# A change to a kernel

A Trainium2 kernel in raw Bass. Each change is traced through the code before it is run; then its result is given, and at the end why.

## The inputs

From the reference program:

~~~python
D_MODEL = 1024
BATCH = 1
SEQ = 256
DEPTH = 1
RET_HEADS = 8
RET_HEAD_DIM = 64
RET_WIDTH = RET_HEADS * RET_HEAD_DIM
RET_CHUNK = 128
MLA_HEADS = 8
MLA_NOPE_DIM = 64
MLA_ROPE_DIM = 32
MLA_V_DIM = 64
MLA_Q_RANK = 256
MLA_KV_RANK = 128
MLA_WIDTH = MLA_HEADS * MLA_V_DIM
MIX_WIDTH = RET_WIDTH + MLA_WIDTH
IN_WIDTH = 4 * RET_WIDTH + MLA_Q_RANK + MLA_KV_RANK + MLA_ROPE_DIM
D_FF = 2816
CONV_WIDTH = 3
Q_BLOCK = 128
ROPE_BASE = 10000.0
EPS = 1e-6
ATTN_GROUPS = ((128, 1), (512, 4), (2048, 16))
ATTN_HEADS_PER_GROUP = 8
ATTN_HEAD_DIM = 64
ATTN_BLOCK = 128
N_ATTN_HEADS = len(ATTN_GROUPS) * ATTN_HEADS_PER_GROUP
ATTN_QKV_WIDTH = 3 * N_ATTN_HEADS * ATTN_HEAD_DIM
ATTN_OUT = ATTN_HEADS_PER_GROUP * ATTN_HEAD_DIM
GLA_HEADS = 4
GLA_DK = D_MODEL // 2
GLA_DV = D_MODEL
GLA_HK = GLA_DK // GLA_HEADS
GLA_HV = GLA_DV // GLA_HEADS
GLA_GATE_RANK = 16
GLA_TAU = 16.0
GLA_CHUNK = 64
D_FF_2 = 4 * D_MODEL
N_BRANCHES = 2
D_IN = sum(_IN_SIZES)
def setup_inputs(seed=0):
    out = dict(first_inputs(seed))
    for name, value in second_inputs(seed + 1).items():
        if name != "x":
            out[name + "_2"] = value
    return out
def setup_inputs(seed=0):
    import zlib
    import numpy as np
    out = dict(_drawn_inputs(seed))
    spreads = {}
    factors = {'ret_gn_w': 5.306,
     'mla_q_norm_w': 8.0,
     'mla_kv_norm_w': 8.0,
     'ffn_norm_w': 3.346,
     'conv_b': 6.606,
     'norm1_g_2': 3.893,
     'attn_q_norm_g_2': 8.0,
     'attn_k_norm_g_2': 8.0,
     'gla_gate_bias_2': 4.11,
     'gla_out_norm_g_2': 8.0,
     'branch_gate_bias_2': 4.026,
     'norm2_g_2': 3.252}
    for name, (base, spread) in spreads.items():
        noise = np.random.default_rng([zlib.crc32(name.encode()), seed]).standard_normal(out[name].shape)
        drawn = base * np.exp(spread * noise) if base else spread * noise
        out[name] = __import__('jax').numpy.asarray(drawn.astype(out[name].dtype))
    for name, factor in factors.items():
        out[name] = (out[name] * factor).astype(out[name].dtype)
    return out
~~~

## The kernel

This version passes the check below. Parts that the changes do not touch are left out, as marked.

~~~python
from collections import namedtuple
from contextlib import ExitStack
import numpy as np
import concourse.bass as bass
from concourse import mybir
P = 128
F32 = mybir.dt.float32
F32R = mybir.dt.float32r
I32 = mybir.dt.int32
ALU = mybir.AluOpType
ACT = mybir.ActivationFunctionType
AX = mybir.AxisListType
TOKENS, D = 256, 1024
TT = TOKENS // P
KT = D // P
EPS = 1e-6
RAW, RING = 3, 4
HALF = 1024
RH, RD = 8, 64
RW = RH * RD
# ... lines 21 to 41 left out
for _name, _n in (("attn_norm_w", 8), ("ffn_norm_w", 8), ("norm1_g_2", 8), ("norm2_g_2", 8),
                  ("branch_gate_bias_2", 16), ("ret_gn_w", 4), ("ones", 4), ("mla_q_norm_w", 2), ("mla_kv_norm_w", 1),
# ... lines 44 to 54 left out
C_DIL = C_DECAY + RH * 3 * P
C_LEVEL = C_DIL + 8 * P
C_END = C_LEVEL + (LEVELS + 1) * P
def constants():
# ... lines 59 to 66 left out
    for h in range(RH):
        log_gamma = np.log1p(-(2.0 ** (-5.0 - h)))
        for n, shift in enumerate((0, P, 0)):
            d = shift + i[None, :] - i[:, None]
            at = C_DECAY + (3 * h + n) * P
            t[:, at:at + P] = np.where(d >= 0, np.exp(log_gamma * np.maximum(d, 0)), 0) * RD ** -0.5
# ... lines 73 to 102 left out
def slab_table(w):
    def rows(x, k0, k1, c0, c1):
        return x[k0 * P:k1 * P, c0:c1].rearrange("(k p) c -> p k c", p=P)
    def chunk(x, c0, c1):
        return [(rows(x, k, k + 4, c0, c1), 2 * (c1 - c0), 0) for k in (0, 4)]
# ... lines 108 to 138 left out
SEMAPHORES = (
    "x_in first_x0 first_x1 first_x2 first_x3 first_w0 first_w1 first_w2 act_warm pe_warm ident_in pos_in consts_in vecs_in fw_in gate_up_in levels_in dil_in out_stored "
    "hi_done lo_done mm_done acc_free0 acc_free1 "
# ... lines 142 to 147 left out
    "ret_centred ret_sq ret_y mixed_turned mixed_hi mixed_lo "
# ... lines 149 to 158 left out
def two_blocks_kernel(nc, w, consts, out):
    with ExitStack() as ctx:
        def sb(name, shape, dt=F32):
            return ctx.enter_context(nc.sbuf_tensor(name, shape, dt))
        bank = ctx.enter_context(nc.psum_tensor("bank", [P, 8, 512], F32))
# ... lines 164 to 184 left out
        a_hi, a_lo = a_both[:, 0], a_both[:, 1]
# ... lines 186 to 199 left out
        def column(name, k=0):
            r = VEC[name][0] + k
            return vec[:, r:r + 1]
# ... lines 203 to 214 left out
        decay = area(9408, RH, 3 * P)
        q_pe = area(12480, TT, MH, PE_D)
        ret_w = area(12992, RH, 3 * P)
        ret_out = area(12992, TT, RW)
# ... lines 219 to 225 left out
        rqT = area(21696, RH // 2, TOKENS)
        rkT = area(22720, RH // 2, TOKENS)
# ... lines 228 to 230 left out
        rope_tmp = area(0, 2, RH * RD // 2)
# ... lines 232 to 283 left out
        def turn(dst, src, rows=P):
            return nc.tensor.transpose(dst, src, ident[0:rows, 0:rows])
        block = ctx.enter_context(nc.Block())
        @block.sync
        def _(sp):
            def load_slab(slot, m, dst, src):
                if not isinstance(m, int) or m >= RAW:
                    sp.wait_ge(s.lo_done, m * 2 - 2 * RAW + 2)
                sp.dma_start(dst, src).then_inc(raw_in[slot], 16)
# ... lines 293 to 316 left out
            sp.dma_start(decay, consts[:, C_DECAY:C_DIL].rearrange("p (h c) -> p h c", h=RH)).then_inc(s.consts_in, 16)
            sp.dma_start(gain_row, w.ffn_norm_row.rearrange("(o d) -> o d", o=1).to_broadcast([P, D])).then_inc(s.gain_in, 16)
# ... lines 319 to 338 left out
            sp.dma_start(fw, w.final_norm_w.rearrange("(o d) -> o d", o=1).to_broadcast([P, D])).then_inc(s.fw_in, 16)
# ... lines 340 to 380 left out
        def _(pe):
            def passes(dst, l_hi, l_lo, r_hi, r_lo, start, stop):
                nc.tensor.matmul(dst, l_hi, r_hi, start=start, stop=False)
                nc.tensor.matmul(dst, l_hi, r_lo, start=False, stop=False)
                return nc.tensor.matmul(dst, l_lo, r_hi, start=False, stop=stop)
            LAST = "last"
            def half_rows(n, width, k0, kn, lhs, accs, first, last, ready=None, i=None):
                q = n % RING
                pe.wait_ge(s.lo_done, n + 1 if i is None else i * 12 + n + 1)
                for k in range(kn):
                    if ready:
                        ready(k0 + k)
                    for a in range(TT):
                        for acc, c0, c1 in accs[a]:
                            at = k * width
                            ins = passes(acc, lhs[0][:, k0 + k, a * P:(a + 1) * P], lhs[1][:, k0 + k, a * P:(a + 1) * P],
                                         w_hi[:, q, at + c0:at + c1], w_lo[:, q, at + c0:at + c1],
                                         first and k == 0, last and k == kn - 1)
                ins.then_inc(s.mm_done, 1)
            def last_halves(n, width, ks, kn, lhs, accs, ready=None):
                pe.wait_ge(s.lo_done, n + 2)
                for a in range(TT):
                    for e in range(2):
                        q = (n + e) % RING
                        for k in range(kn):
# ... lines 406 to 408 left out
                            for acc, c0, c1 in accs[a]:
                                at = k * width
                                ins = passes(acc, l_hi, l_lo, w_hi[:, q, at + c0:at + c1], w_lo[:, q, at + c0:at + c1],
# ... lines 412 to 423 left out
            def half_columns(n, kn, c, dst, lhs, i=None, ready=None):
                q = n % RING
                pe.wait_ge(s.lo_done, n + 1 if i is None else i * 12 + n + 1)
                for t in range(c):
                    for k in range(kn):
# ... lines 429 to 432 left out
                        ins = passes(dst[:, t * TOKENS:(t + 1) * TOKENS], wh, wl, lhs[0][:, k, :], lhs[1][:, k, :],
                                     k == 0, k == kn - 1)
                ins.then_inc(s.mm_done, 1)
            def wide_columns(n, acc, i=None, ready=None, src=h_both, ks=range(KT)):
                q = n % RING
                pe.wait_ge(s.lo_done, n + 1 if i is None else i * 12 + n + 1)
                for k in ks:
                    if ready:
                        ready(k)
                    nc.tensor.matmul(acc.rearrange("p (o t) -> p o t", o=2), w_hi[:, q, k * P:(k + 1) * P], src[:, :, k, :],
                                     start=k == 0, stop=False)
                    ins = nc.tensor.matmul(acc[:, 0:TOKENS], w_lo[:, q, k * P:(k + 1) * P], src[:, 0, k, :],
# ... lines 445 to 447 left out
            def turn_x(src, added, banks=(4, 5, 6, 7)):
                for a in range(TT):
                    added(a)
                    for k in range(KT):
                        ins = turn(bank[:, banks[k // 2], k % 2 * TOKENS + a * P:k % 2 * TOKENS + (a + 1) * P],
# ... lines 453 to 455 left out
            def turn_tiles(count, src, done, banks=(4, 5, 6, 7), free=None):
                for k in range(count):
                    b = banks[k // 2]
                    if k % 2 == 0 and free:
                        free(k // 2)
                    for a in range(TT):
                        at = k % 2 * TOKENS + a * P
                        ins = turn(bank[:, b, at:at + P], src(a, k))
                    if k % 2 == 1 or k == count - 1:
                        ins.then_inc(done, 1)
            h, al = (h_hi, h_lo), (a_hi, a_lo)
# ... lines 467 to 477 left out
            turn_tiles(3, lambda a, k: proj[:, a, 2048 + k * P:2176 + k * P], s.latents_turned)
# ... lines 479 to 481 left out
            for a in range(TT):
                for k in range(2):
                    q = (10 + k) % RING
                    ins = passes(bank[:, 6, a * 256:(a + 1) * 256], a_hi[:, k, a * P:(a + 1) * P],
                                 a_lo[:, k, a * P:(a + 1) * P], w_hi[:, q, 512:768], w_lo[:, q, 512:768], k == 0, k == 1)
            ins.then_inc(s.uq_pe_done, 1)
            pe.wait_ge(s.acc_free1, 1)
            for j in range(MH // 2):
                for k in range(2):
                    q = (10 + k) % RING
                    ins = passes(bank[:, 2 + j // 2, j % 2 * TOKENS:(j % 2 + 1) * TOKENS], w_hi[:, q, j * P:(j + 1) * P],
                                 w_lo[:, q, j * P:(j + 1) * P], a_hi[:, k, :], a_lo[:, k, :], k == 0, k == 1)
            ins.then_inc(s.mm_done, 2)
            pe.wait_ge(s.lo_done, 13)
            for j in range(MH // 2):
                q = 12 % RING
                ins = passes(bank[:, 4 + j // 2, j % 2 * TOKENS:(j % 2 + 1) * TOKENS], w_hi[:, q, j * P:(j + 1) * P],
                             w_lo[:, q, j * P:(j + 1) * P], a_hi[:, 2, :], a_lo[:, 2, :], True, True)
# ... lines 500 to 505 left out
            for g in range(2):
                for a in range(TT):
                    turn(bank[:, 2, g * TOKENS + a * P:g * TOKENS + (a + 1) * P],
                         q_pe[:, a, 4 * g:4 * g + 4, :].rearrange("p h c -> p (h c)"))
            for o in range(2):
                for a in range(TT):
                    ins = turn(bank[:, 3, o * TOKENS + a * P:o * TOKENS + (a + 1) * P],
# ... lines 513 to 524 left out
            def fill_units(count):
                for _ in range(count):
# ... lines 527 to 551 left out
            def mla_turn(hd):
# ... lines 553 to 557 left out
                for n in range(3):
                    ins = turn(bank[:, 6, n * P:(n + 1) * P], sT[:, hd // 2 % 2, hd % 2, n * P:(n + 1) * P])
                ins.then_inc(s.mla_turned, 1)
            def mla_value(j):
# ... lines 562 to 570 left out
                for a in range(TT):
                    for e in range(2):
                        at = 32 + 4 * j + 2 * e + a
                        ins = nc.tensor.matmul(bank[e * MV:(e + 1) * MV, 7, TOKENS + a * P:TOKENS + (a + 1) * P],
                                               st[:, at:at + 1].to_broadcast([P, MV]), ident[:], start=True, stop=True)
                ins.then_inc(s.mla_pv, 1)
            def ret_score(j):
# ... lines 578 to 581 left out
                for part in range(2):
                    for e in range(2):
                        r = e * RD
                        q_, k_ = rqT[r:r + RD, j, :], rkT[r:r + RD, j, :]
# ... lines 586 to 594 left out
            for j in range(MH // 2):
                fill_units(2 if j == 0 else 1)
                mla_turn(2 * j)
                if j == 2:
                    pe.wait_ge(s.acc_free1, 4)
                    pe.wait_ge(s.ret_roped, 1)
                    turn_tiles(4, lambda a, k: proj[:, a, k * P:(k + 1) * P], s.ret_q_turned, (2, 3))
# ... lines 602 to 607 left out
                if j == 2:
                    pe.wait_ge(s.ret_qT, 1)
                    pe.wait_ge(s.ret_roped, 2)
                    turn_tiles(4, lambda a, k: proj[:, a, 512 + k * P:640 + k * P], s.ret_k_turned, (2, 3))
                if j == 3:
                    ret_score(1)
                fill_units(1)
                if j == 3:
                    ret_score(2)
                mla_value(j)
                if j + 1 < MH // 2:
                    fill_units(1)
            ret_score(3)
            pe.wait_ge(s.mla_masked, MH)
            for hd in range(RH):
                pe.wait_ge(s.ret_masked, hd + 1)
                v = [proj[:, a, 1024 + hd * RD:1024 + (hd + 1) * RD] for a in range(TT)]
                o = [bank[:, 4 + hd // 4, a * 256 + hd % 4 * RD:a * 256 + (hd % 4 + 1) * RD] for a in range(TT)]
                w_ = ret_w[:, hd, :]
                for n, (a, t) in enumerate(((0, 0), (1, 0), (1, 1))):
                    for e in range(2):
                        q0 = e * P // 2
                        ins = nc.tensor.matmul(o[a][q0:q0 + P // 2], w_[:, n * P + q0:n * P + q0 + P // 2], v[t],
                                               start=t == 0, stop=t == a)
                ins.then_inc(s.ret_o_head, 1)
            pe.wait_ge(s.acc_free0, 5)
            for i in range(8):
                if i < 4:
# ... lines 636 to 647 stand in the diff
                    ins = turn(bank[:, 4 + 2 * a + half, k % 4 * P:(k % 4 + 1) * P], xn[:, a, k * P:(k + 1) * P])
                ins.then_inc(s.x_turned, 1)
            pe.wait_ge(s.lo_done, 32)
            for a in range(TT):
                for k in range(4):
                    q, at = (30 + k // 2) % RING, k % 2 * 512
                    if a == 1 and k == LOW_AT:
                        turn_half(0, 0)
                        turn_half(1, 0)
                    ins = passes(out_bank(C_OUT + 1, a), a_hi[:, k, a * P:(a + 1) * P], a_lo[:, k, a * P:(a + 1) * P],
                                 w_hi[:, q, at:at + 512], w_lo[:, q, at:at + 512], False, k == 3)
                ins.then_inc((s.tile_done, s.mm_done)[a], a + 1)
            turn_half(0, 1)
            def up_part(n, acc, ks):
                q = n % RING
                pe.wait_ge(s.lo_done, n + 1)
                for k in ks:
                    ins = passes(acc[:, 0:TOKENS], w_hi[:, q, k * P:(k + 1) * P], w_lo[:, q, k * P:(k + 1) * P],
                                 h_hi[:, k, :], h_lo[:, k, :], k == 0, k == KT - 1)
                if k == KT - 1:
                    ins.then_inc(s.mm_done, 1)
            def ff1_up(n, e, i=None, j0=None, ready=None):
# ... lines 670 to 674 left out
            down_banks = [[(bank[:, 4 + 2 * a + b, :], 512 * b, 512 * b + 512) for b in range(2)] for a in range(TT)]
            def ff_down(n, at, first, last, act, i=None, lhs=al):
                act()
                for k in range(2):
                    half_rows(n + k, 1024, at + k, 1, lhs, down_banks, first and k == 0, last and k == 1, None, i)
# ... lines 680 to 692 left out
            for a in range(TT):
                ins = nc.tensor.matmul(bank[:, 3, a * P:(a + 1) * P], st[:, 2 + a:3 + a].to_broadcast([P, P]), ident[:],
                                       start=True, stop=True)
            ins.then_inc(s.ffn_row, 1)
            up_part(n1 + 2, bank[:, 2, :], high)
            pe.wait_ge(s.ffn_row_in, 1)
            up_part(n1 + 3, bank[:, 3, :], range(KT))
            for f in range(4):
                if f % 2 == 0:
                    pe.wait_ge(s.ffn_summed, f // 2 + 1)
                up_part(n1 + 4 + f, bank[:, f, :], range(KT))
            pe.wait_ge(s.ffn_scaled, 2)
            ff_down(n1 + 8, 0, True, False, lambda: pe.wait_ge(s.act_lo_done, 1))
            ff1_up(n1 + 10, 0, None, 2, lambda k: pe.wait_ge(s.ffn_lo_done, k // 4 + 1) if k % 4 == 0 else None)
            ff_down(n1 + 14, 2, False, False, lambda: pe.wait_ge(s.act_lo_done, 2))
            with pe.Fori(1, CH1 // 2 - 1) as i:
                ff1_up(n1 + 4, 1, i, 1)
                ff_down(n1 + 8, 0, False, False, lambda: pe.wait_ge(s.act_lo_done, i * 2 + 1), i)
                ff1_up(n1 + 10, 0, i, 2)
                ff_down(n1 + 14, 2, False, False, lambda: pe.wait_ge(s.act_lo_done, i * 2 + 2), i)
            n, last = 2 * M_FF1_LATE, 2 * (CH1 // 2 - 1)
# ... lines 714 to 730 stand in the diff
                pe.wait_ge(s.x_tiles, 2 + a)
                for half in range(2):
                    for k in range(4):
                        ins = turn(bank[:, 4 * a + half, k * P:(k + 1) * P], x[:, a, (4 * half + k) * P:(4 * half + k + 1) * P])
# ... lines 735 to 743 stand in the diff
            pe.wait_ge(s.acc_free1, 5)
# ... lines 745 to 756 stand in the diff
                                     w_hi[:, q, k * 512:(k + 1) * 512], w_lo[:, q, k * 512:(k + 1) * 512], t == 0, t == KT - 1)
                    if a == 1:
                        ins.then_inc(s.mm_done, 1)
            chunk_rows(n2 + 4, C_GLA + 1, 512, h)
            pe.wait_ge(s.acc_free1, 6)
            pe.wait_ge(s.inverse_rms, 2)
            for f in range(2):
                q = (n2 + 8 + f) % RING
                pe.wait_ge(s.lo_done, n2 + 9 + f)
                for k in range(4):
                    ins = passes(bank[0:16, 2, 0:TOKENS], w_hi[:, q, k * 16:(k + 1) * 16], w_lo[:, q, k * 16:(k + 1) * 16],
                                 h_hi[:, 4 * f + k, :], h_lo[:, 4 * f + k, :], f == k == 0, f == 1 and k == 3)
                ins.then_inc(s.mm_done, 1)
            for a in range(TT):
                ins = nc.tensor.matmul(bank[0:16, 3, a * P:(a + 1) * P],
                                       st[:, 8 + a:9 + a].to_broadcast([P, 16]), ident[:], start=True, stop=True)
            ins.then_inc(s.pa_done, 1)
            chunk_rows(n2 + 10, C_GLA + 3, 512, h, halves=(0, 1))
            pe.wait_ge(s.acc_free1, 7)
            pe.wait_ge(s.gate_up_in, 16)
            for hd in range(GH):
# ... lines 778 to 780 left out
            turn_tiles(4, lambda a, k: gqk[:, 0, a, k * P:(k + 1) * P], s.gla_turned, (4, 5))
# ... lines 782 to 784 left out
            turn_tiles(4, lambda a, k: gqk[:, 1, a, k * P:(k + 1) * P], s.gla_turned, (6, 7))
            chunk_rows(n2 + 14, C_GLA + 4, 512, h)
            pe.wait_ge(s.gla_qT, 1)
            for a in range(TT):
                ins = nc.tensor.matmul(bank[:, 4, a * P:(a + 1) * P],
                                       st[:, 8 + a:9 + a].to_broadcast([P, P]), ident[:], start=True, stop=True)
# ... lines 791 to 795 left out
            def turn_heads(t):
# ... lines 797 to 802 left out
                turn_tiles(4, lambda a, k: a_tok[:, t % 3, a, k * P:(k + 1) * P], s.att_turned, (6, 7))
# ... lines 804 to 849 left out
            def fill(parts):
                for _ in range(parts):
# ... lines 852 to 854 left out
                    if part == 0:
# ... lines 856 to 858 left out
                        elif f % 2 == 0 and j >= 2:
                            pe.wait_ge(s.gate_free, j - 1)
                    acc = bank[:, 2 + j % 2, f % 2 * TOKENS:(f % 2 + 1) * TOKENS]
                    for k in (2 * part, 2 * part + 1):
                        wh, wl = w_hi[:, n % RING, k * P:(k + 1) * P], w_lo[:, n % RING, k * P:(k + 1) * P]
                        ins = passes(acc, wh, wl, h_hi[:, k, :], h_lo[:, k, :], k == 0, k == KT - 1)
                    if part == 3:
                        ins.then_inc(s.mm_done, 1)
            def att_score(v):
# ... lines 868 to 871 left out
                elif v >= 2:
# ... lines 873 to 881 left out
            def att_turn(u):
# ... lines 883 to 885 left out
                for b in range(4):
                    ins = turn(bank[:, 6, b * P:(b + 1) * P], p[:, u % 2, b * P:(b + 1) * P])
# ... lines 888 to 903 left out
            for v in range(AH):
# ... lines 905 to 907 left out
                if v + 1 == AH:
                    pe.wait_ge(s.gla_ready, 1)
                    pe.wait_ge(s.att_masked, 2 * AH)
                    turn_tiles(4, lambda a, k: go[:, a, k * P:(k + 1) * P], s.go_turned, (4, 5))
                fill(3)
                if v + 1 == AH:
                    turn_tiles(4, lambda a, k: go[:, a, 512 + k * P:640 + k * P], s.go_turned, (0, 1))
# ... lines 915 to 919 left out
            oa_both, go_both = (a_hi, a_lo), (a_hi[:, 4:12, :], a_lo[:, 4:12, :])
# ... lines 921 to 936 left out
            def turn_last(a):
                pe.wait_ge((s.x_tiles, s.acc_free0)[a], (4, 16)[a])
                for k in range(4):
                    ins = turn(bank[:, 6 + a, k * P:(k + 1) * P], x[:, a, (4 + k) * P:(5 + k) * P])
# ... lines 941 to 943 left out
            turn_tiles(4, lambda a, k: x[:, a, k * P:(k + 1) * P], s.x_turned, (4, 5))
# ... lines 945 to 980 left out
            last_halves(2 * M_END - 2, 1024, (0, 1), 1, h, down_banks)
        @block.scalar
        def _(act):
# ... lines 984 to 988 left out
            def split_hi(n, size, cols, i=None):
# ... lines 990 to 992 left out
                elif half == 0 or n == 3:
                    landed = 16 * (m // RAW + (m % RAW > 0))
                    act.wait_ge(raw_in[m % RAW], landed if i is None else i * 32 + landed)
                if i is not None or n >= RING:
                    act.wait_ge(s.mm_done, n - RING + 1 if i is None else i * 12 + n - RING + 1)
                dst = w_hi[:, n % RING, 0:size]
                if cols:
                    dst = dst.rearrange("p (k c) -> p k c", c=cols // 2)
                nc.scalar.copy(dst, raw_half(m % RAW, half, size, cols)).then_inc(s.hi_done, 1)
            def hi(*ns, i=None):
                for n in ns:
                    _, size, cols = table[n // 2] if n // 2 in table else (None, HALF, ffn_columns(n // 2))
                    split_hi(n, size, cols, i)
            def evacuate(dst, src, c, mm, func=ACT.Copy, rms=None):
                act.wait_ge(s.mm_done, mm)
                if rms is None:
                    ins = nc.scalar.activation(dst, src, func)
                else:
                    for a in range(TT):
                        ins = nc.scalar.activation(dst[:, a], src[:, a], func, scale=st[:, rms + a:rms + a + 1])
                ins.then_inc(acc_free[c % 2], 1)
            def mean_squares():
                for a in range(TT):
# ... lines 1016 to 1028 stand in the diff
            nc.scalar.copy(st[:, 95:96], st[:, 94:95])
            for q in range(4):
                if q > 0:
                    act.wait_ge(first_x[q], 16)
                    for k in (2 * q, 2 * q + 1):
                        ins = nc.scalar.activation(h_hi[:, k, :], xT[:, k, :], ACT.Copy, scale=gain0[:, k:k + 1])
                    ins.then_inc(s.h_hi_done, 1)
                hi(q)
            hi(4, 5)
            act.wait_ge(s.x_in, 16)
            mean_squares()
            hi(6, 7, 8)
            act.wait_ge(s.inverse_rms, 1)
            evacuate(proj[:, :, 2048:2464], pair(0, 416), 0, 4, rms=2)
            act.wait_ge(s.acc_free0, 1)
            for a in range(TT):
                nc.scalar.activation(xn[:, a, 0:QR], proj[:, a, 2048:2304], ACT.Square, scale=QR ** -0.5,
                                     accum_out=st[:, 4 + a:5 + a])
            for a in range(TT):
                ins = nc.scalar.activation(xn[:, a, QR:QR + KVR], proj[:, a, 2304:2432], ACT.Square,
                                           scale=KVR ** -0.5, accum_out=st[:, 6 + a:7 + a])
            ins.then_inc(s.ssq, 1)
# ... lines 1051 to 1053 left out
            turned_hi(a_hi, 0, 3, s.latents_turned, 0,
                      lambda k: column("mla_q_norm_w", k) if k < 2 else column("mla_kv_norm_w"), s.latents_hi)
# ... lines 1056 to 1059 left out
            nc.scalar.activation(st[:, 95:96], column("ones"), ACT.Exp)
# ... lines 1061 to 1091 left out
            def out_hi_mla(j):
                act.wait_ge(s.mla_o, j + 1)
                nc.scalar.copy(a_hi[:, 4 + j, :], o_mla[:, j % 2, :]).then_inc(s.mla_hi, 1)
# ... lines 1095 to 1107 left out
            evacuate(proj[:, :, 1024:1536], pair(7), 7, 20, rms=2)
            inverse_rows(1)
            hi(23)
            out_hi_mla(1)
            mla_weights_back(4)
            act.wait_ge(s.ret_q_turned, 2)
            nc.scalar.copy(flat(rqT), flat(bank[:, 2:4, :])).then_inc(s.ret_qT, 1)
            hi(24)
            mla_weights_back(5)
            weights(3)
            act.wait_ge(s.ret_k_turned, 2)
            nc.scalar.copy(flat(rkT), flat(bank[:, 2:4, :])).then_inc(s.ret_kT, 1)
            inverse_rows(2)
            hi(25)
            out_hi_mla(2)
            mla_weights_back(6)
            hi(26)
            mla_weights_back(7)
            inverse_rows(3)
            evacuate(proj[:, :, 1536:2048], pair(8), 8, 24, ACT.Silu, rms=2)
            out_hi_mla(3)
            hi(27)
# ... lines 1130 to 1136 stand in the diff
                return nc.scalar.activation(squares[:, 2 * a + half, :], x[:, a, cols], ACT.Square, scale=D ** -0.5,
                                            accum_out=st[:, at:at + 1])
            def ffn_hi(a, half):
                act.wait_ge(s.x_turned, 2 * half + a + 1)
                nc.scalar.copy(h_hi[:, 4 * half:4 * half + 4, a * P:(a + 1) * P],
                               bank[:, 4 + 2 * a + half, :].rearrange("p (k t) -> p k t", t=P)).then_inc(s.h_hi_done, 1)
            hi(33)
            act.wait_ge(s.acc_free0, 6)
            half_squares(0, 0)
            half_squares(1, 0)
            ffn_hi(0, 0)
            ffn_hi(1, 0)
            hi(34)
            ffn_hi(0, 1)
            act.wait_ge(s.x_tiles, 1)
            half_squares(0, 1)
            act.wait_ge(s.acc_free1, 5)
            half_squares(1, 1).then_inc(s.ssq, 1)
            ffn_hi(1, 1)
            hi(35, 36)
            act.wait_ge(s.ffn_row, 1)
            nc.scalar.copy(rms_row, bank[:, 3, 0:TOKENS]).then_inc(s.ffn_row_in, 1)
# ... lines 1159 to 1177 left out
            def ff1_chunk(j, e, mm, split1, split2, split3):
# ... lines 1179 to 1191 left out
                nc.scalar.copy(flat(a_hi[:, 2 * e:2 * e + 2, :]), act1[:, e, :]).then_inc(s.act_hi_done, 1)
# ... lines 1193 to 1212 left out
            def act_hi(chunk, e, at):
                act.wait_ge(s.act_ready, chunk + 1)
                nc.scalar.copy(flat(a_hi[:, at:at + 2, :]), act1[:, e, :]).then_inc(s.act_hi_done, 1)
# ... lines 1216 to 1235 left out
            def in2_hi(a, half):
                act.wait_ge(s.x_turned, 4 + 2 * a + half + 1)
                for k in range(4):
                    t = 4 * half + k
                    ins = nc.scalar.activation(h_hi[:, t, a * P:(a + 1) * P], bank[:, 4 * a + half, k * P:(k + 1) * P], ACT.Copy,
                                               scale=column("norm1_g_2", t))
# ... lines 1242 to 1271 left out
            for hd in range(GH):
                ins = nc.scalar.activation(z[:, hd * TOKENS:(hd + 1) * TOKENS],
                                           bank[:, 6 + hd // 2, hd % 2 * TOKENS:(hd % 2 + 1) * TOKENS], ACT.Identity,
                                           bias=column("gla_gate_bias_2", hd))
# ... lines 1276 to 1290 left out
            def heads_out(t):
                nth = t // 3 * 2 + t % 3
                act.wait_ge(s.att_turned, 2 * nth + 2)
                dst = (aqT, akT)[t % 3][:, t // 3 * 4:t // 3 * 4 + 4, :]
                nc.scalar.activation(dst.rearrange("p (b k) t -> p b (k t)", b=2), bank[:, 6:8, :], ACT.Copy,
                                     scale=column(("attn_q_norm_g_2", "attn_k_norm_g_2")[t % 3])).then_inc(s.att_T, 1)
            for t in range(3 * AG + 2):
# ... lines 1298 to 1306 left out
                else:
                    dst = av[:, :, g * 512:g * 512 + 512] if part == 2 else a_tok[:, part]
                    act.wait_ge(s.row_taken, 1)
                    evacuate(dst, pair(C_ATT + t), C_ATT + t, n + 4, rms=12)
# ... lines 1311 to 1333 left out
            def gate(g):
                act.wait_ge(s.gate_free, 2 * g + 2)
                for k in range(4 * g, 4 * g + 4):
                    out_ = gates[k // KT][:, k % KT, :]
                    ins = nc.scalar.activation(out_, out_, ACT.Sigmoid, bias=column("branch_gate_bias_2", k))
# ... lines 1339 to 1344 left out
            def out_hi(a):
                act.wait_ge(s.att_pv, 4 * a + 4)
                nc.scalar.copy(a_hi[:, 0:4, :].rearrange("p k (t o) -> p k t o", o=TT)[:, :, :, a],
# ... lines 1348 to 1364 left out
            turned_hi(a_hi, 4, 4, s.go_turned, 0, lambda k: column("gla_out_norm_g_2", k % 2), s.go_hi)
            turned_hi(a_hi, 8, 4, s.go_turned, 2, lambda k: column("gla_out_norm_g_2", k % 2), s.go_hi, (0, 1))
# ... lines 1367 to 1369 left out
            def mixed_hi(q):
# ... lines 1371 to 1380 left out
            mixed_hi(0)
            hi(n + 10)
            mixed_hi(1)
            hi(n + 11, n + 12, n + 13)
            mixed_hi(2)
            hi(n + 14, n + 15)
            mixed_hi(3)
            hi(*range(n + 16, n + 20))
            hi(n + 20)
            turned_hi(h2_hi, 0, 4, s.x_turned, 8, lambda k: column("norm2_g_2", k), s.h_hi_done)
            hi(n + 21)
            def last_hi(a):
                act.wait_ge(s.x_turned, 11 + a)
                for k in range(4):
                    ins = nc.scalar.activation(h2_hi[:, 4 + k, a * P:(a + 1) * P], bank[:, 6 + a, k * P:(k + 1) * P], ACT.Copy,
                                               scale=column("norm2_g_2", 4 + k))
# ... lines 1397 to 1424 left out
        def _(dve):
# ... lines 1426 to 1430 left out
            def lo(*ns, i=None):
                for n in ns:
                    _, size, cols = table[n // 2] if n // 2 in table else (None, HALF, ffn_columns(n // 2))
                    dve.wait_ge(s.hi_done, n + 1 if i is None else i * 12 + n + 1)
                    dst, h = w_lo[:, n % RING, 0:size], w_hi[:, n % RING, 0:size].bitcast(F32)
                    if cols:
                        dst = dst.rearrange("p (k c) -> p k c", c=cols // 2)
                        h = h.rearrange("p (k c) -> p k c", c=cols // 2)
                    nc.vector.tensor_tensor(dst, raw_half(n // 2 % RAW, n % 2, size, cols), h, ALU.subtract).then_inc(
                        s.lo_done, 1)
            def root_guess(v, src, y, t):
                link(nc.vector.tensor_scalar(v, src, EPS, None, ALU.add))
                link(nc.vector.tensor_scalar(t.bitcast(I32), v.bitcast(I32), 1, None, ALU.arith_shift_right))
                return nc.vector.tensor_scalar(y.bitcast(I32), t.bitcast(I32), -1, ROOT_GUESS, ALU.mult, ALU.add)
            def inverse_root(v, src=None, done=None, count=None):
                n = v.shape[1]
                y, t = newton[:, 0, 0:n], newton[:, 1, 0:n]
                link(root_guess(v, v if src is None else src, y, t))
                for step in range(3):
                    link(nc.vector.scalar_tensor_tensor(t, y, -0.5, v, ALU.mult, ALU.mult))
                    link(nc.vector.tensor_tensor(t, t, y, ALU.mult))
                    ins = nc.vector.scalar_tensor_tensor(y if step < 2 else v, t, 1.5, y, ALU.add, ALU.mult)
                    if step < 2 or done is None:
                        link(ins)
# ... lines 1455 to 1468 stand in the diff
                x1, x2 = t[:, a, :, 0:half], t[:, a, :, half:width]
                cos, sin = [angle[:, f, a, lane:lane + half].rearrange("p (o f) -> p o f", o=1).to_broadcast(
                    [P, heads, half]) for f in range(2)]
                t1, t2 = [rope_tmp[:, f, 0:heads * half].rearrange("p (h f) -> p h f", f=half) for f in range(2)]
                nc.vector.tensor_tensor(t1, x1, sin, ALU.mult)
                nc.vector.tensor_tensor(t2, x2, sin, ALU.mult)
                nc.vector.tensor_tensor(x1, x1, cos, ALU.mult)
                link(nc.vector.tensor_tensor(x2, x2, cos, ALU.mult))
                nc.vector.tensor_tensor(x1, x1, t2, ALU.subtract)
                return nc.vector.tensor_tensor(x2, x2, t1, ALU.add)
            nc.vector.memset(warm, 0.0).then_inc(s.pe_warm, 1)
            nc.vector.memset(st[:, 94:95], 0.0).then_inc(s.act_warm, 1)
            for q in range(4):
                if q == 0:
                    dve.wait_ge(s.first_x0, 16)
                    for k in range(2):
                        ins = nc.vector.tensor_scalar(h_hi[:, k, :], xT[:, k, :], gain0[:, k:k + 1], None, ALU.mult)
                    link(ins)
                else:
                    dve.wait_ge(s.h_hi_done, q)
                for k in (2 * q, 2 * q + 1):
                    ins = nc.vector.scalar_tensor_tensor(h_lo[:, k, :], xT[:, k, :], gain0[:, k:k + 1],
# ... lines 1491 to 1496 left out
            nc.vector.tensor_scalar(column("attn_q_norm_g_2"), column("attn_q_norm_g_2"), -AD ** -0.5, None, ALU.mult)
# ... lines 1498 to 1526 left out
            turned_lo(a_lo, a_hi, 0, 3, s.latents_hi, 0,
                      lambda k: column("mla_q_norm_w", k) if k < 2 else column("mla_kv_norm_w"), s.latents_lo)
# ... lines 1529 to 1534 left out
            nc.vector.tensor_copy(k_slots[:, :, 0::2, :], key_pe.to_broadcast([P, TT, 3, PE_D]))
            lo(12, 13)
            ret_q, ret_k = [proj[:, :, c:c + 512].rearrange("p a (h c) -> p a h c", c=RD) for c in (0, 512)]
# ... lines 1538 to 1542 left out
            link(rotate(ret_q, RH, RD, 0, 0))
            lo(16)
            rotate(ret_q, RH, RD, 0, 1).then_inc(s.ret_roped, 1)
# ... lines 1546 to 1567 left out
            def out_lo_mla(j):
                dve.wait_ge(s.mla_hi, j + 1)
                nc.vector.tensor_tensor(a_lo[:, 4 + j, :], o_mla[:, j % 2, :], a_hi[:, 4 + j, :].bitcast(F32),
# ... lines 1571 to 1582 left out
            link(rotate(ret_k, RH, RD, 0, 0))
# ... lines 1584 to 1590 left out
            rotate(ret_k, RH, RD, 0, 1).then_inc(s.ret_roped, 1)
# ... lines 1592 to 1608 left out
            out_lo_mla(3)
            oh = proj[:, :, 0:512].rearrange("p a (h c) -> p a h c", c=RD)
            mean = st[:, 48:64].rearrange("p (a h o) -> p a h o", a=2, o=1)
            var = st[:, 64:80].rearrange("p (a h o) -> p a h o", a=2, o=1)
            summed = [bank[:, 4 + r, :].rearrange("p (a h c) -> p a h c", a=2, c=RD) for r in range(2)]
            for r in range(2):
                if r == 1:
                    lo(27)
                dve.wait_ge(s.ret_o_head, 4 * r + 4)
                link(nc.vector.tensor_reduce(st[:, 48:64].rearrange("p (a h) -> p a h", a=2)[:, :, 4 * r:4 * r + 4],
                                             summed[r], AX.X, ALU.add))
            link(nc.vector.tensor_scalar(st[:, 48:64], st[:, 48:64], -1.0 / RD, None, ALU.mult))
            for r in range(2):
                ins = nc.vector.tensor_tensor(oh[:, :, 4 * r:4 * r + 4, :], summed[r],
                                              mean[:, :, 4 * r:4 * r + 4].to_broadcast([P, TT, 4, RD]), ALU.add)
            ins.then_inc(s.ret_centred, 1)
            dve.wait_ge(s.ret_centred, 1)
            dve.wait_ge(s.acc_free0, 5)
            nc.vector.tensor_tensor(ret_out, proj[:, :, 0:512], proj[:, :, 1536:2048], ALU.mult)
            dve.wait_ge(s.ret_sq, 1)
            link(nc.vector.tensor_reduce(st[:, 64:80].rearrange("p (a h) -> p a h", a=2),
                                         xn[:, :, 0:512].rearrange("p a (h c) -> p a h c", c=RD), AX.X, ALU.add))
# ... lines 1631 to 1640 stand in the diff
                xc = x[:, :, 512 * (c - first):512 * (c - first) + 512]
                nc.vector.tensor_tensor(xc, pair(c), xc, ALU.add).then_inc(acc_free[c % 2], 1)
            def add_tile(c, first, a, count, done):
                dve.wait_ge((s.tile_done, s.mm_done)[a], count)
                xc = x[:, a, 512 * (c - first):512 * (c - first) + 512]
                nc.vector.tensor_tensor(xc, out_bank(c, a) if first == C_OUT else pair(c)[:, a], xc, ALU.add).then_inc(done, 1)
            def gained(a, half):
                cols = slice(half * 512, half * 512 + 512)
                nc.vector.tensor_tensor(xn[:, a, cols], x[:, a, cols], gain_row[:, cols], ALU.mult).then_inc(s.x_scaled, 1)
            def ffn_lo(a, half):
                dve.wait_ge(s.h_hi_done, 3 + 2 * half + a + 1)
                ks, ts = slice(4 * half, 4 * half + 4), slice(a * P, (a + 1) * P)
                nc.vector.tensor_tensor(h_lo[:, ks, ts], bank[:, 4 + 2 * a + half, :].rearrange("p (k t) -> p k t", t=P),
                                        h_hi[:, ks, ts].bitcast(F32), ALU.subtract).then_inc(s.h_lo_done, 1)
            lo(32)
            dve.wait_ge(s.mm_done, 30)
            nc.vector.tensor_tensor(x[:, :, 0:512], bank[:, 0:2], x[:, :, 0:512], ALU.add).then_inc(s.acc_free0, 1)
            dve.wait_ge(s.gain_in, 16)
            dve.wait_ge(s.acc_free0, 6)
            gained(0, 0)
            gained(1, 0)
            add_tile(C_OUT + 1, C_OUT, 0, 1, s.x_tiles)
# ... lines 1663 to 1678 left out
            def rescale(half):
                nc.vector.tensor_tensor(scaled[:, half].rearrange("p a (k t) -> p a k t", t=P),
                                        bank[:, 4 + half:8:2].rearrange("p a (k t) -> p a k t", t=P),
                                        rows.to_broadcast([P, TT, 4, P]), ALU.mult).then_inc(s.ffn_scaled, 1)
# ... lines 1683 to 1690 left out
            def up_sum(j, e, v):
                if isinstance(j, int) and j < 2:
                    dve.wait_ge(s.mm_done, 2 * M_FF1 + 4 * j + 2 * v + 2)
                    nc.vector.tensor_tensor(up1[:, v, e, :].rearrange("p (f a t) -> p f a t", f=2, a=TT),
                                            bank[:, 2 * v:2 * v + 2, 0:TOKENS].rearrange("p f (a t) -> p f a t", a=TT),
                                            rms_row.rearrange("p (o a t) -> p o a t", o=1, a=TT).to_broadcast([P, 2, TT, P]),
# ... lines 1697 to 1714 left out
            def ff1_chunk(j, e, split1, split2, split3):
# ... lines 1716 to 1725 left out
                nc.vector.tensor_tensor(flat(a_lo[:, 2 * e:2 * e + 2, :]), act1[:, e, :],
                                        flat(a_hi[:, 2 * e:2 * e + 2, :]).bitcast(F32), ALU.subtract).then_inc(
# ... lines 1728 to 1748 left out
            def act_lo(chunk, e, at):
                dve.wait_ge(s.act_hi_done, chunk + 1)
                nc.vector.tensor_tensor(flat(a_lo[:, at:at + 2, :]), act1[:, e, :], flat(a_hi[:, at:at + 2, :]).bitcast(F32),
# ... lines 1752 to 1772 left out
            def add_down(nth, mm, done, inverse_ms=None, tiles=range(TT)):
                for a in tiles:
# ... lines 1775 to 1780 left out
                    ins.then_inc(done, 1)
            def in2_lo(a, half):
                dve.wait_ge(s.h_hi_done, 7 + 2 * a + half + 1)
                for k in range(4):
                    t = 4 * half + k
                    ins = nc.vector.scalar_tensor_tensor(
                        h_lo[:, t, a * P:(a + 1) * P], bank[:, 4 * a + half, k * P:(k + 1) * P], column("norm1_g_2", t),
# ... lines 1788 to 1828 left out
            def level_distance(t):
                b = 2 * P if t == 0 else 2 << (LEVELS - t)
                r, d = [v.rearrange("p (n t) -> p n t", t=b) for v in (run, z)]
                middle = r[:, :, b // 2 - 1:b // 2].to_broadcast([P, GH * TOKENS // b, b // 2])
# ... lines 1833 to 1838 left out
            def over_rms(t):
                dve.wait_ge(s.root_found, 2 * (t // 3) + t % 3 + 1)
                r = st[:, 48:64].rearrange("p (a h o) -> p a h o", a=2, o=1)
                for a in range(TT):
                    v = a_tok[:, t % 3, a, :].rearrange("p (h c) -> p h c", c=AD)
                    ins = nc.vector.tensor_tensor(v, v, r[:, a].to_broadcast([P, AH, AD]), ALU.mult)
                ins.then_inc(s.att_scaled, 1)
            dve.wait_ge(s.levels_in, 16)
            for t in range(3 * AG + 2):
# ... lines 1848 to 1876 left out
                elif 2 <= t <= 9:
                    lv = LEVELS if t == 9 else LEVELS - t + 1
                    mask = levels[:, lv:lv + 1, :].bitcast(I32).to_broadcast([P, 8, P])
# ... lines 1880 to 1887 left out
            def out_lo(a):
                dve.wait_ge(s.oa_hi, a + 1)
                o_hi, o_lo = [v[:, 0:4, :].rearrange("p k (t o) -> p k t o", o=TT)[:, :, :, a] for v in (a_hi, a_lo)]
                nc.vector.tensor_tensor(o_lo, bank[:, 7, :].rearrange("p (k t) -> p k t", k=4), o_hi.bitcast(F32),
                                        ALU.subtract).then_inc(s.oa_lo, 1)
            def gate_scaled(j):
                dve.wait_ge(s.mm_done, 2 * M_GATE + 2 * j + 2)
                nc.vector.tensor_tensor(gates[j // 4][:, j % 4 * 2:j % 4 * 2 + 2, :],
                                        bank[:, 2 + j % 2, :].rearrange("p (k t) -> p k t", k=2),
                                        r_row.rearrange("p (o t) -> p o t", o=1).to_broadcast([P, 2, TOKENS]),
# ... lines 1898 to 1938 left out
            turned_lo(a_lo, a_hi, 4, 4, s.go_hi, 0, lambda k: column("gla_out_norm_g_2", k % 2), s.go_lo)
            turned_lo(a_lo, a_hi, 8, 4, s.go_hi, 2, lambda k: column("gla_out_norm_g_2", k % 2), s.go_lo, (0, 1))
# ... lines 1941 to 1969 left out
            turned_lo(h2_lo, h2_hi, 0, 4, s.h_hi_done, 11, lambda k: column("norm2_g_2", k), s.h_lo_done)
            lo(n + 21)
            add_tile(C_OUT2 + 1, C_OUT2, 0, 3, s.x_tiles)
            def last_lo(a):
                dve.wait_ge(s.h_hi_done, 14 + a)
                for k in range(4):
                    out_ = h2_lo[:, 4 + k, a * P:(a + 1) * P]
                    ins = nc.vector.scalar_tensor_tensor(out_, bank[:, 6 + a, k * P:(k + 1) * P], column("norm2_g_2", 4 + k),
# ... lines 1978 to 2012 left out
def kernel(**inputs):
# ... lines 2014 to 2021 left out
    turned = np.asarray(inputs["x"])[0].T.reshape(KT, P, TOKENS).transpose(1, 0, 2).reshape(P, KT * TOKENS)
# ... lines 2023 to 2026 left out
    laid_out = {"ffn_norm_row": np.asarray(inputs["ffn_norm_w"]).reshape(-1), "w_uq": parted(uq, [0, 2, 1, 3, 4, 6, 5, 7]), "w_ukv": parted(ukv), "x_turned": np.concatenate([vectors["attn_norm_w"].reshape(KT, P).T, turned], axis=1),
# ... lines 2028 to 2039 left out
~~~

## The check

Each version is built for the chip and then run in the instruction-level simulator with its race detector on. The run must end, and the outputs must be finite and agree with the reference within bounds. A version can fail by a data race, a semaphore race, a deadlock, NaN or inf, wrong values, a read of memory that it has not written, or a refusal by the build. The simulator fills memory that was never written with NaN and refuses most reads of bytes that still belong to an earlier tile. The race detector takes semaphore waits and drains, with what follows from them, as order. Queue order serves between TensorE's matmuls and transposes, except in the row-tile case below; on another engine it does not order a compute instruction's write after an earlier compute instruction's read, whatever the distance. It also counts as data races, when nothing orders them, two engines on one PSUM bank and 32-partition quadrant, reads included; two matmuls from different row tiles of one tiling mode into one bank and quadrant; and two Pool instructions in which different Q7 cores both read or both write the same 16 partitions, the cores being counted from each operand's start partition. A wait on an engine's compute instruction covers its earlier compute instructions. Most reads of SBUF or PSUM bytes last written under another tensor's name are refused, padding included.

## Change 1, to the kernel above

~~~diff
--- before.py
+++ after.py
@@ -636,12 +636,16 @@
                     pe.wait_ge(s.mla_lo, i + 1)
                 if i == 7:
                     pe.wait_ge(s.mla_o, MH // 2)
-                    pe.wait_ge(s.ret_y, 1)
-                    turn_tiles(4, lambda a, k: ret_out[:, a, k * P:(k + 1) * P], s.mixed_turned, (6, 7))
+                    for a in range(TT):
+                        pe.wait_ge(s.ret_y, a + 1)
+                        for k in range(4):
+                            ins = turn(bank[:, (6, 7, 4, 5)[k], a * P:(a + 1) * P], ret_out[:, a, k * P:(k + 1) * P])
+                            if a == 1:
+                                ins.then_inc(s.mixed_turned, 1)
                 unit(24 + i // 2, i % 2, 4 + i % 4, C_OUT + (i < 4), al, i % 4 == 0, False)
             for e in range(2):
                 half_rows(28 + e, 512, 2 * e, 2, al, [[(out_bank(C_OUT, a), 0, 512)] for a in range(TT)], False, e == 1,
-                          lambda k: pe.wait_ge(s.mixed_lo, k // 2 + 1) if k % 2 == 0 else None)
+                          lambda k: pe.wait_ge(s.mixed_lo, k + 1))
             def turn_half(a, half):
                 pe.wait_ge(s.x_scaled, 2 * half + a + 1)
                 for k in range(4 * half, 4 * half + 4):
@@ -714,17 +718,17 @@
             ff1_up(n, 1, None, last + 1)
             ff1_up(n + 4, 0, None, last + 2)
             ff_down(n + 8, 0, False, False, lambda: pe.wait_ge(s.act_lo_done, CH1 - 2))
-            def down_tile(a, n, at, final):
-                for k in range(2):
+            def down_tile(a, n, at, final, parts=((0, (0, 1)), (1, (0, 1)))):
+                for k, columns in parts:
                     q = (n + k) % RING
                     if a == 0:
                         pe.wait_ge(s.lo_done, n + k + 1)
-                    for acc, c0, c1 in down_banks[a]:
+                    for acc, c0, c1 in [down_banks[a][b] for b in columns]:
                         ins = passes(acc, a_hi[:, at + k, a * P:(a + 1) * P], a_lo[:, at + k, a * P:(a + 1) * P],
                                      w_hi[:, q, c0:c1], w_lo[:, q, c0:c1], False, final and k == 1)
-                    if a == 1:
+                    if a == 1 and 1 in columns:
                         ins.then_inc(s.mm_done, 1)
-                    elif final and k == 1:
+                    elif a == 0 and final and k == 1:
                         ins.then_inc(s.tile_done, 1)
             n2 = 2 * M_IN2
             def turn_tile(a):
@@ -735,9 +739,10 @@
                     ins.then_inc(s.x_turned, 1)
             pe.wait_ge(s.act_lo_done, CH1 - 1)
             down_tile(0, n + 10, 2, False)
+            down_tile(1, n + 10, 2, False, ((0, (0,)),))
             pe.wait_ge(s.act_lo_done, CH1)
             down_tile(0, n + 12, 4, True)
-            down_tile(1, n + 10, 2, False)
+            down_tile(1, n + 10, 2, False, ((0, (1,)), (1, (0, 1))))
             pe.wait_ge(s.ffn_summed, 2 * CH1)
             turn_tile(0)
             down_tile(1, n + 12, 4, True)
@@ -745,12 +750,12 @@
             for a in range(TT):
                 for e in range(4):
                     q = (n2 + e) % RING
+                    if a == 0 and e == 2:
+                        turn_tile(1)
                     if a == 0:
                         pe.wait_ge(s.lo_done, n2 + e + 1)
                     if e % 2 == 0:
                         pe.wait_ge(s.h_lo_done, 8 + 2 * a + e // 2 + 1)
-                    if a == 0 and e == 2:
-                        turn_tile(1)
                     for k in range(2):
                         t = 2 * e + k
                         ins = passes(pair(C_GLA)[:, a], h_hi[:, t, a * P:(a + 1) * P], h_lo[:, t, a * P:(a + 1) * P],
@@ -1016,13 +1021,14 @@
                     ins = nc.scalar.activation(xn[:, a, :], x[:, a, :], ACT.Square, scale=D ** -0.5,
                                                accum_out=st[:, a:a + 1])
                 ins.then_inc(s.ssq, 1)
-            def turned_hi(dst, at, count, turned, before, gain, done, banks=(4, 5, 6, 7)):
+            def turned_hi(dst, at, count, turned, before, gain, done, banks=(4, 5, 6, 7), each=False):
+                n = 1 if each else 2
                 for k in range(count):
-                    if k % 2 == 0:
-                        act.wait_ge(turned, before + k // 2 + 1)
-                    ins = nc.scalar.activation(dst[:, at + k, :], bank[:, banks[k // 2], k % 2 * 256:k % 2 * 256 + 256],
+                    if k % n == 0:
+                        act.wait_ge(turned, before + k // n + 1)
+                    ins = nc.scalar.activation(dst[:, at + k, :], bank[:, banks[k // n], k % n * 256:k % n * 256 + 256],
                                                ACT.Copy, scale=gain(k))
-                    if k % 2 == 1 or k == count - 1:
+                    if k % n == n - 1 or k == count - 1:
                         ins.then_inc(done, 1)
             nc.scalar.dma_start(vec[:], w.vectors).then_inc(s.vecs_in, 16)
             act.wait_ge(s.act_warm, 1)
@@ -1130,7 +1136,7 @@
             act.wait_ge(s.ret_centred, 1)
             nc.scalar.activation(xn[:, :, 0:512], proj[:, :, 0:512], ACT.Square, scale=RD ** -0.5).then_inc(s.ret_sq, 1)
             hi(28, 29, 30)
-            turned_hi(a_hi, 0, 4, s.mixed_turned, 0, lambda k: column("ret_gn_w", k), s.mixed_hi, (6, 7))
+            turned_hi(a_hi, 0, 4, s.mixed_turned, 0, lambda k: column("ret_gn_w", k), s.mixed_hi, (6, 7, 4, 5), True)
             hi(31, 32)
             def half_squares(a, half):
                 cols, at = slice(half * 512, half * 512 + 512), a + 10 * half
@@ -1455,14 +1461,15 @@
                 if done is not None:
                     ins.then_inc(done, 1)
                     dve.wait_ge(done, count)
-            def turned_lo(dst, dst_hi, at, count, hi_done, before, gain, done, banks=(4, 5, 6, 7)):
+            def turned_lo(dst, dst_hi, at, count, hi_done, before, gain, done, banks=(4, 5, 6, 7), each=False):
+                n = 1 if each else 2
                 for k in range(count):
-                    if k % 2 == 0:
-                        dve.wait_ge(hi_done, before + k // 2 + 1)
+                    if k % n == 0:
+                        dve.wait_ge(hi_done, before + k // n + 1)
                     ins = nc.vector.scalar_tensor_tensor(
-                        dst[:, at + k, :], bank[:, banks[k // 2], k % 2 * 256:k % 2 * 256 + 256], gain(k),
+                        dst[:, at + k, :], bank[:, banks[k // n], k % n * 256:k % n * 256 + 256], gain(k),
                         dst_hi[:, at + k, :].bitcast(F32), ALU.mult, ALU.subtract)
-                    if k % 2 == 1 or k == count - 1:
+                    if k % n == n - 1 or k == count - 1:
                         ins.then_inc(done, 1)
             def rotate(t, heads, width, lane, a):
                 half = width // 2
@@ -1631,10 +1638,9 @@
             inverse_root(st[:, 64:80])
             for a in range(TT):
                 y = ret_out[:, a, :].rearrange("p (h c) -> p h c", c=RD)
-                ins = nc.vector.tensor_tensor(y, y, var[:, a].to_broadcast([P, RH, RD]), ALU.mult)
-            ins.then_inc(s.ret_y, 1)
+                nc.vector.tensor_tensor(y, y, var[:, a].to_broadcast([P, RH, RD]), ALU.mult).then_inc(s.ret_y, 1)
             lo(28)
-            turned_lo(a_lo, a_hi, 0, 4, s.mixed_hi, 0, lambda k: column("ret_gn_w", k), s.mixed_lo, (6, 7))
+            turned_lo(a_lo, a_hi, 0, 4, s.mixed_hi, 0, lambda k: column("ret_gn_w", k), s.mixed_lo, (6, 7, 4, 5), True)
             lo(29, 30, 31)
             def add_chunk(c, first, mm):
                 dve.wait_ge(s.mm_done, mm)
~~~

### Trace

1. The hunks in order.
- PE, `i == 7`: the `ret_out` transposes are reordered tile by tile, waiting `ret_y` at 1 then 2. Chunk k goes to bank (6, 7, 4, 5)[k], columns `a*P:(a+1)*P`. `mixed_turned` now rises four times.
- PE, `half_rows(28 + e, ...)`: `ready` waits `mixed_lo >= k + 1` for every k.
- PE, `down_tile`: a `parts` argument selects (k, column halves); the conditions on `mm_done` and `tile_done` change.
- PE: part of `down_tile(1, n + 10, ...)` moves ahead of the `act_lo_done >= CH1` wait; touches bank 6.
- PE: `turn_tile(1)` moves ahead of the `lo_done` and `h_lo_done` waits at `a == 0, e == 2`; banks 4 and 5.
- ACT `turned_hi` and DVE `turned_lo` gain `each`; the mixed calls use banks (6, 7, 4, 5), one chunk per bank.
- DVE: `ret_y` is incremented once per tile.

2. Semaphore counts of the mixed path. DVE raises `ret_y` to 1 after tile 0 and 2 after tile 1; PE waits 1 and 2. Each value is met by one increment. With `a == 1`, k = 0..3 raise `mixed_turned` to 1, 2, 3, 4; `turned_hi` with `n = 1` waits `k + 1` and raises `mixed_hi` to 4. `turned_lo` waits `mixed_hi >= k + 1` and raises `mixed_lo` to 4. In `half_rows`, `k0 + k` is 0, 1 for e = 0 and 2, 3 for e = 1, so the waits are 1, 2, 3, 4. The counts agree. With `each=False`, `n = 2` reproduces the old indices for all other callers.

3. Layout. PE writes chunk k to `bank[:, b, 0:128]` (a = 0) and `128:256` (a = 1). ACT and DVE read `k % 1 * 256 = 0`, so columns 0:256 of `banks[k]`: chunk 0 bank 6, chunk 1 bank 7, chunk 2 bank 4, chunk 3 bank 5. All 256 columns are written before the increment, because the a = 0 transposes precede the a = 1 transposes, and the Trainium skill page "TensorE: Matmul & The Clock Gate" states that matmuls start and complete in program order; a transpose is a matmul.

4. Do two engines meet on one bank during the handover? ACT reads bank 6 after `mixed_turned >= 1`, while PE still writes banks 7, 4, 5: different banks. PE's last write to bank 6 is the one carrying that increment. DVE reads `banks[k]` after `mixed_hi >= k + 1`, when ACT has finished that bank and moved to the next. No bank is shared in time.

5. Are banks 4 and 5 free for the new transposes? They held the retention outputs `o`, `bank[:, 4 + hd // 4, ...]`. DVE reads them as `summed[r]`; the last read carries `ins.then_inc(s.ret_centred, 1)`, followed by `dve.wait_ge(s.ret_centred, 1)`, and `ret_y` comes later on DVE. PE's `pe.wait_ge(s.ret_y, 1)` therefore covers those reads. ACT's printed lines there read `proj`, not banks 4 or 5. Banks 6 and 7 had these transposes before; `pe.wait_ge(s.mla_o, MH // 2)` stays, and `ret_y >= 1` still covers every earlier DVE instruction.

6. Do the transposes disturb an open accumulation in `out_bank`? Its definition and that of `unit` are left out. The printed `nc.vector.tensor_tensor(x[:, :, 0:512], bank[:, 0:2], ...)` after `mm_done >= 30` places `C_OUT` in banks 0 and 1. For `C_OUT + 1`, `turn_half(0, 0)` and `turn_half(1, 0)` write banks 4 and 6 while tile 1's group is open, and `turn_half(0, 1)` writes bank 5 with only an `x_scaled` wait; banks 2 and 3 fit that use. The printed lines place no group in 4 or 5, though tile 0's bank is inferred.

7. Next writers of banks 4 to 7. `turn_half` writes `bank[:, 4 + 2 * a + half]`: banks 4, 6, 5, then 7. Before it PE has waited `mixed_lo >= 4` in `half_rows(29, ...)`, which follows DVE's read of bank 5 and, through `mixed_hi >= 4`, all ACT reads. Closed by that wait.

8. `ret_out` read at `ret_y >= 1` while DVE scales tile 1: `ret_out[:, 0]` and `ret_out[:, 1]` are disjoint SBUF bytes. `a_hi[:, 0:4]` writes: before, chunks 0 and 1 were written after `mixed_turned >= 1`; now chunk 0 is, at the same place in PE's queue, ahead of `unit` for i = 7, which reads index `4 + 7 % 4 = 7`. No overlap.

9. Deadlock in the mixed path? `ret_y` reaches 2 before `lo(28)` on DVE, as the old single increment did. ACT runs `hi(28, 29, 30)` before `turned_hi`; `hi(30)` needs `mm_done >= 27`, supplied by the units, unchanged in position relative to the transposes' dependency on `ret_y`. No new cycle appears.

10. `down_tile` increments. Old `mm_done` from `down_tile(1, n + 10)`: two. New: the early call has `columns = (0,)`, `1 in columns` false, `a == 0` false, no increment. The later call gives `(0, (1,))` one and `(1, (0, 1))` one: two in all, at the same queue position. Slot n + 10 is released only after both halves used it, and the wait covers the earlier matmul. `tile_done` still fires once, for `a == 0, final, k == 1`; `down_tile(1, n + 12, 4, True)` takes the `mm_done` branch.

11. The moved matmuls. They write `down_banks[1][0]`, bank 6, with `start` False, inside the group opened by `ff_down(n1 + 8, ..., True, ...)`. They read `a_hi[:, 2]` tile 1, covered by `act_lo_done >= CH1 - 1`, the wait `down_tile(0, n + 10, 2, ...)` uses for the same index, and slot `(n + 10) % RING`, covered by that call's `lo_done` wait. Bank 6 receives k = 0 early and k = 1 later; bank 7 receives both later: each term once. No other engine touches bank 6 until `mm_done` after the final pass.

12. `turn_tile(1)` moved up. It waits `x_tiles >= 3` and writes banks `4 * 1 + half`, 4 and 5. The two waits it now precedes are `lo_done >= n2 + 3` and `h_lo_done >= 8 + 0 + 1 + 1 = 10`. Question: did `h_lo_done >= 10` guard banks 4 and 5? That count belongs to `in2_lo(0, 1)`, which reads bank 1. Banks 4 and 5 were read by DVE's `add_down` for tile 0, which raises `x_tiles` to 2; PE waited on that in `turn_tile(0)`, and `x_tiles >= 3` covers it again. The body of `add_down` is left out.

13. Can the earlier `x_tiles >= 3` wait block? PE waited it two waits later before, with no increment between, and all three waits must pass before the e = 2 matmuls either way. `x_turned` rises earlier, in the same order: 5, 6, then 7, 8. ACT's `in2_hi(1, half)` reads banks 4 and 5 after those values and writes `h_hi` columns of tile 1, while PE reads tile 0 columns. `pair(C_GLA)` is not printed; it was already open at e = 0, 1 when `turn_tile(1)` ran, so the interleaving of PE writes is identical.

14. Weighing. No printed line shows a fault: counts match, layouts match, no space is added and the operands are of the former kinds. The riskiest new access is the transposes into banks 4 and 5, closed against DVE's reads by `pe.wait_ge(s.ret_y, a + 1)` and against the next writer by the `mixed_lo >= 4` wait. The residual doubt is the unprinted `out_bank` and any unprinted waiter on the recounted semaphores. The forecast is a pass.

Verdict before the run: it passes the check (chance of passing: 82 in 100).

### Result

The version passed the check. It also gave the right result on a Trainium2 chip.

## Why change 1 passed

A near version failed with a data race:

~~~text
PsumBankConflict: PSUM bank conflict (core 0): DVE READ(bank) and the earlier Activation READ(bank) both use PSUM bank 6, partitions 0-31, and nothing orders them: the earlier instruction is Activation instruction #103 and engine DVE is only synchronized with Activation instructions through #102.
Prior Instruction I-4965 : ACT Activation out=[dt.float32r@a_both_set+256:[[6144, 128], [1, 256]]] in=[dt.float32@bank_set+3328:[[4096, 128], [1, 256]], 0, dt.float32@vec_set+49:[[251, 128], [1, 1]], 0] func=ActivationFunctionType.Copy  update:S[mixed_hi]++1
[cut]
~~~

From that version to this one:

~~~diff
--- before.py
+++ after.py
@@ -640,7 +640,6 @@
                         pe.wait_ge(s.ret_y, a + 1)
                         for k in range(4):
-                            at = k % 2 * TOKENS + a * P
-                            ins = turn(bank[:, 6 + k // 2, at:at + P], ret_out[:, a, k * P:(k + 1) * P])
-                            if a == 1 and k % 2 == 1:
+                            ins = turn(bank[:, (6, 7, 4, 5)[k], a * P:(a + 1) * P], ret_out[:, a, k * P:(k + 1) * P])
+                            if a == 1:
                                 ins.then_inc(s.mixed_turned, 1)
                 unit(24 + i // 2, i % 2, 4 + i % 4, C_OUT + (i < 4), al, i % 4 == 0, False)
@@ -1024,10 +1023,11 @@
                 ins.then_inc(s.ssq, 1)
             def turned_hi(dst, at, count, turned, before, gain, done, banks=(4, 5, 6, 7), each=False):
+                n = 1 if each else 2
                 for k in range(count):
-                    if k % 2 == 0:
-                        act.wait_ge(turned, before + k // 2 + 1)
-                    ins = nc.scalar.activation(dst[:, at + k, :], bank[:, banks[k // 2], k % 2 * 256:k % 2 * 256 + 256],
+                    if k % n == 0:
+                        act.wait_ge(turned, before + k // n + 1)
+                    ins = nc.scalar.activation(dst[:, at + k, :], bank[:, banks[k // n], k % n * 256:k % n * 256 + 256],
                                                ACT.Copy, scale=gain(k))
-                    if each or k % 2 == 1 or k == count - 1:
+                    if k % n == n - 1 or k == count - 1:
                         ins.then_inc(done, 1)
             nc.scalar.dma_start(vec[:], w.vectors).then_inc(s.vecs_in, 16)
@@ -1137,5 +1137,5 @@
             nc.scalar.activation(xn[:, :, 0:512], proj[:, :, 0:512], ACT.Square, scale=RD ** -0.5).then_inc(s.ret_sq, 1)
             hi(28, 29, 30)
-            turned_hi(a_hi, 0, 4, s.mixed_turned, 0, lambda k: column("ret_gn_w", k), s.mixed_hi, (6, 7), True)
+            turned_hi(a_hi, 0, 4, s.mixed_turned, 0, lambda k: column("ret_gn_w", k), s.mixed_hi, (6, 7, 4, 5), True)
             hi(31, 32)
             def half_squares(a, half):
@@ -1463,13 +1463,12 @@
                     dve.wait_ge(done, count)
             def turned_lo(dst, dst_hi, at, count, hi_done, before, gain, done, banks=(4, 5, 6, 7), each=False):
+                n = 1 if each else 2
                 for k in range(count):
-                    if each:
-                        dve.wait_ge(hi_done, before + k + 1)
-                    elif k % 2 == 0:
-                        dve.wait_ge(hi_done, before + k // 2 + 1)
+                    if k % n == 0:
+                        dve.wait_ge(hi_done, before + k // n + 1)
                     ins = nc.vector.scalar_tensor_tensor(
-                        dst[:, at + k, :], bank[:, banks[k // 2], k % 2 * 256:k % 2 * 256 + 256], gain(k),
+                        dst[:, at + k, :], bank[:, banks[k // n], k % n * 256:k % n * 256 + 256], gain(k),
                         dst_hi[:, at + k, :].bitcast(F32), ALU.mult, ALU.subtract)
-                    if each or k % 2 == 1 or k == count - 1:
+                    if k % n == n - 1 or k == count - 1:
                         ins.then_inc(done, 1)
             def rotate(t, heads, width, lane, a):
@@ -1642,5 +1641,5 @@
                 nc.vector.tensor_tensor(y, y, var[:, a].to_broadcast([P, RH, RD]), ALU.mult).then_inc(s.ret_y, 1)
             lo(28)
-            turned_lo(a_lo, a_hi, 0, 4, s.mixed_hi, 0, lambda k: column("ret_gn_w", k), s.mixed_lo, (6, 7), True)
+            turned_lo(a_lo, a_hi, 0, 4, s.mixed_hi, 0, lambda k: column("ret_gn_w", k), s.mixed_lo, (6, 7, 4, 5), True)
             lo(29, 30, 31)
             def add_chunk(c, first, mm):
~~~

The change hands the turned `ret_out` from ScalarE to VectorE one chunk at a time, so both engines read PSUM at once. The deciding rule is in the Trainium skill page "PSUM — Partial Sum Buffer" and the message applies it: two engines on one bank and quadrant collide, reads against reads and disjoint columns included.

The near version signalled per chunk but kept two chunks per bank (`banks[k // 2]`, banks `(6, 7)`). `turned_lo` read chunk 0 in bank 6 at `mixed_hi >= 1`, while `turned_hi` read chunk 1 in the same bank. The message names that ScalarE read: I-4965 reads `bank_set+3328` = 6 × 512 + 256 and writes `a_both_set+256`, chunk 1. DVE was synchronized only through #102, likely the copy of chunk 0; the DVE instruction is cut, likely chunk 0's `scalar_tensor_tensor`. The original kernel was safe because `done` rose only at `k % 2 == 1`, after both reads of a bank.

This version gives each chunk its own bank: `(6, 7, 4, 5)` with `n = 1`, so `dve.wait_ge(hi_done, before + k // n + 1)` covers the one read `turned_hi` makes of `banks[k // n]`. Banks 4 and 5 are free because `pe.wait_ge(s.ret_y, a + 1)` follows DVE's reads of `summed`.

The trace in hindsight. Step 4 decided it: one chunk per bank, and DVE reads `banks[k]` only after `mixed_hi >= k + 1`; step 5 closed banks 4 and 5. Steps 6, 8, 12 and 13 rested on left-out lines or inference: `out_bank`, `unit`, the body of `add_down` with the `x_tiles` counts, and `pair(C_GLA)`. The passing run with the race detector, and the right result on the chip, settle those doubts for this build: no open group in banks 4 or 5 was disturbed, and no unprinted wait broke on the recounted semaphores.

To carry over. When a ScalarE-to-VectorE handover out of PSUM is made finer, check that each signal covers every read that the first engine still makes of that bank and quadrant, not only the same columns. Where extra banks are taken to allow this, trace the wait that orders their last reader before the new writes.
